# A change to a kernel

A Trainium2 kernel in raw Bass. Each change is traced through the code before it is run; then its result is given, and at the end why.

## The inputs

From the reference program:

~~~python
D_MODEL = 1024
BATCH = 1
SEQ = 2048
DEPTH = 1
D_MIX = D_MODEL
DN_WIDTH = D_MIX // 2
DN_HEADS = 4
DN_HEAD_DIM = DN_WIDTH // DN_HEADS
DN_CONV = 4
DN_CHUNK = 64
CF_WIDTH = D_MIX - DN_WIDTH
CF_KERNEL = 31
IN_COLS = 4 * DN_WIDTH + 2 * DN_HEADS + 2 * CF_WIDTH
N_GROUPS = 8
EXPERTS_PER_GROUP = 8
N_EXPERTS = N_GROUPS * EXPERTS_PER_GROUP
TOP_K = 2
D_EXPERT = D_MODEL // 2
MOE_BLOCK = 128
EPS = 1e-6
N_MOD = 6
kernel_name = "hybrid_deltanet_conformer_hmoe_block"
F32 = jnp.float32
_drawn_inputs = setup_inputs
def setup_inputs(seed: int = 0) -> dict:
    key = jax.random.key(seed)
    ks = jax.random.split(key, 32)
    L, D = DEPTH, D_MODEL
    nrm = lambda k, shape, s: jax.random.normal(k, shape, F32) * s
    gain = lambda k, shape: 1.0 + 0.02 * jax.random.normal(k, shape, F32)
    dt = jnp.exp(jax.random.uniform(ks[7], (L, DN_HEADS), F32) * (math.log(0.1) - math.log(1e-3)) + math.log(1e-3))
    return {
        "x": nrm(ks[0], (BATCH, SEQ, D), 1.0),
        "c": nrm(ks[1], (BATCH, D), 1.0),
        "w_ada": nrm(ks[2], (L, D, N_MOD * D), 0.5 * D ** -0.5),
        "b_ada": nrm(ks[3], (L, N_MOD * D), 0.02),
        "norm_pre_mix": gain(ks[4], (L, D)),
        "norm_post_mix": gain(ks[5], (L, D)),
        "w_in": nrm(ks[6], (L, D, IN_COLS), D ** -0.5),
        "dn_conv_w": nrm(ks[8], (L, DN_CONV, 3 * DN_WIDTH), DN_CONV ** -0.5),
        "dn_a_log": jnp.log(jax.random.uniform(ks[9], (L, DN_HEADS), F32, 1.0, 16.0)),
        "dn_dt_bias": dt + jnp.log(-jnp.expm1(-dt)),
        "dn_norm_w": gain(ks[10], (L, DN_HEAD_DIM)),
        "cf_pw1_b": nrm(ks[11], (L, 2 * CF_WIDTH), 0.02),
        "cf_dw_w": nrm(ks[12], (L, CF_KERNEL, CF_WIDTH), CF_KERNEL ** -0.5),
        "cf_dw_b": nrm(ks[13], (L, CF_WIDTH), 0.02),
        "cf_ln_w": gain(ks[14], (L, CF_WIDTH)),
        "cf_ln_b": nrm(ks[15], (L, CF_WIDTH), 0.02),
        "w_out": nrm(ks[16], (L, D_MIX, D), D_MIX ** -0.5),
        "norm_pre_ffn": gain(ks[17], (L, D)),
        "norm_post_ffn": gain(ks[18], (L, D)),
        "w_router_group": nrm(ks[19], (L, D, N_GROUPS), D ** -0.5),
        "b_router_group": nrm(ks[20], (L, N_GROUPS), 0.01),
        "w_router_expert": nrm(ks[21], (L, D, N_EXPERTS), D ** -0.5),
        "b_router_expert": nrm(ks[22], (L, N_EXPERTS), 0.01),
        "w_gate": nrm(ks[23], (L, N_EXPERTS, D, D_EXPERT), D ** -0.5),
        "w_up": nrm(ks[24], (L, N_EXPERTS, D, D_EXPERT), D ** -0.5),
        "w_down": nrm(ks[25], (L, N_EXPERTS, D_EXPERT, D), D_EXPERT ** -0.5),
    }
def setup_inputs(seed=0):
    import zlib
    import numpy as np
    out = dict(_drawn_inputs(seed))
    spreads = {}
    factors = {'cf_ln_b': 2.693, 'norm_post_ffn': 8.0, 'b_router_expert': 2.887}
    for name, (base, spread) in spreads.items():
        noise = np.random.default_rng([zlib.crc32(name.encode()), seed]).standard_normal(out[name].shape)
        drawn = base * np.exp(spread * noise) if base else spread * noise
        out[name] = __import__('jax').numpy.asarray(drawn.astype(out[name].dtype))
    for name, factor in factors.items():
        out[name] = (out[name] * factor).astype(out[name].dtype)
    return out
~~~

## The kernel

This version passes the check below. Parts that the changes do not touch are left out, as marked.

~~~python
import itertools
from contextlib import ExitStack
import numpy as np
import concourse.bass as bass
from concourse import mybir
from concourse.alu_op_type import AluOpType as ALU
P = 128
SEQ, D = 2048, 1024
NCH = SEQ // P
KD = D // P
HEADS, HD = 4, 128
DNW = HEADS * HD
CFW = D - DNW
CFG = CFW // P
DNT, CFT = 4, 31
QKVG = 3 * DNW // P
# ... lines 17 to 20 left out
NG, EPG = 8, 8
NE = NG * EPG
NR = NG + NE
DE = 512
KE = DE // P
EPS = 1e-6
ROOT_D = float(D) ** 0.5
# ... lines 28 to 43 left out
ADA = 6 * D // 512
ADA_FIRST = 4
PT = 32
# ... lines 47 to 53 stand in the diff
FORCED = float(1 << 18)
FIRST_RANK, LAST_RANK = GROUPS, NE - 1
F32, BF16, I32, U32 = mybir.dt.float32, mybir.dt.bfloat16, mybir.dt.int32, mybir.dt.uint32
# ... lines 57 to 63 left out
CH_LNW, CH_LNB = CH_DWB + CFG, CH_DWB + 2 * CFG
# ... lines 65 to 70 left out
R_COLS = R_RB + NR
# ... lines 72 to 89 left out
def over_cols(ap, n):
    return ap.unsqueeze(2).to_broadcast([ap.shape[0], ap.shape[1], n])
def over_heads(ap, n):
    return ap.unsqueeze(1).to_broadcast([ap.shape[0], n, ap.shape[1]])
def build_mixer(nc, t, r, dram):
    sems = []
    with ExitStack() as own:
        def sb(name, shape, dt=F32):
            return own.enter_context(nc.sbuf_tensor(name, shape, dt))
# ... lines 99 to 106 left out
        cv, qkvT, mixT = t.late[:, 0:QKVG, :], t.late[:, QKVG:2 * QKVG, :], t.late[:, 2 * QKVG:, :]
        cvf = sb("cvf", [P, CFG, P])
        glut_zn = sb("glut_zn", [P, CFG + HEADS, P])
        glut, zn, zg = glut_zn[:, 0:CFG, :], glut_zn[:, CFG:, :], sb("zg", [P, HEADS, HD])
        small = sb("small", [P, 104])
        h2n = sb("h2n", [P, D])
        sq = cv[:, 0:HEADS, :]
        x1 = sb("x1", [P, D])
# ... lines 115 to 123 left out
        M, S = sb("M", [P, HEADS, P]), sb("S", [P, HEADS, P])
# ... lines 125 to 133 left out
        (ss0, rs0, ss1, rs1, ss2, rs2, v0, v1, v2) = (small[:, n:n + 1] for n in range(9))
        ssn = small[:, 10:14]
        bal, en, e8 = small[:, 26:34], small[:, 34:42], small[:, 42:50]
        l4, sp4, g4 = small[:, 50:54], small[:, 54:58], small[:, 58:62]
# ... lines 138 to 143 stand in the diff
        lnv, lnr = sb("ln_variance", [P, 1]), sb("ln_rstd", [P, 1])
        lgs = sb("lgs", [P, NR])
        adab = sb("ada_bias", [P, 4 * KD])
# ... lines 147 to 149 left out
        pb = [h2n[:, 512 * u:512 * u + 512] for u in range(2)]
        bias, barow = x1[:, 0:512], x1[0:2 * KD, 512:512 + P]
        def ps(name, shape):
            return own.enter_context(nc.psum_tensor(name, shape, F32))
        wide = ps("wide_ps", [P, D])
        pj = [ps("pj0_ps", [P, 4, P]), ps("pj1_ps", [P, 4, P])]
        misc = ps("misc_ps", [P, 512])
# ... lines 157 to 159 left out
        pjf = [bank[:].rearrange("p a b -> p (a b)") for bank in pj]
        wideT = wide[:].rearrange("p (k c) -> p k c", k=KD)
        ada_part, ada_sum = wide[:, 0:512], wide[:, 512:1024]
        e_cn, e_col, e_rows, e_ids = pjf[1][:, 0:NE], pjf[1][0:NE, NE:NE + 1], pjf[1][:, P:P + 2 * NE], pjf[1][0:1, 2 * P:2 * P + 2]
        m_ssq, m_gate = misc[:, 0:8], misc[:, 8:16]
        m_mean, m_lnr, m_lg, m_var = misc[:, 128:256], misc[:, 256:384], misc[:, 384:384 + NR], misc[:, 40:41]
# ... lines 166 to 191 left out
        (mean_ps, xc_ready, xc_sq, var_ps, lnr_var, lnr_ready, lnd_ready, lnr_ps, cfn_ready, cf_ready) = map(sem, (
            "mean_ps", "xc_ready", "xc_sq", "var_ps", "lnr_var", "lnr_ready", "lnd_ready", "lnr_ps", "cfn_ready",
            "cf_ready"))
        (xr_loaded, mix_ps, mix_ss, mix_var, mix_rstd, mix_normed, x1_ready, x1_ss, x1_var, x1_rstd,
         h2n_ready, x1_out, h2n_out, h2T_ps, h2T_ready, lg_ps, lg_ready, lg_out, o_den, consts_set) = map(sem, (
            "xr_loaded", "mix_ps", "mix_ss", "mix_var", "mix_rstd", "mix_normed", "x1_ready", "x1_ss",
            "x1_var", "x1_rstd", "h2n_ready", "x1_out", "h2n_out", "h2T_ps", "h2T_ready", "lg_ps",
            "lg_ready", "lg_out", "o_den", "consts_set"))
        inverse_step = sem("inverse_step")
        choice_step, early_in = sem("choice_step"), sem("early_logits_in")
        params_in, rows_in, late_in, bias_in, vector_once, tensor_once, scalar_once = map(sem, (
# ... lines 203 to 210 stand in the diff
        wout_in = [sem("w_out_in0"), sem("w_out_in1")]
        ada_ps, part_read, sum_ps, sum_read, g2_out = map(sem, (
            "ada_ps", "ada_part_read", "ada_sum_ps", "ada_sum_read", "g2_out"))
# ... lines 214 to 219 left out
        x1d = dram["x1"].rearrange("(n p) d -> n p d", p=P)
        h2d = dram["h2"].rearrange("(n p) d -> n p d", p=P)
# ... lines 222 to 231 left out
        def _(sp):
            def load_x(j):
                sp.wait_ge(xnT_ps, j)
                sp.dma_start(xin[:], chunk(xd, j)).then_inc(x_loaded, 16)
            def load_xr(i):
# ... lines 237 to 242 stand in the diff
                sp.dma_start(chunk(x1d, i), x1[:]).then_inc(x1_out, 16)
                sp.wait_ge(h2n_ready, i + 1)
                sp.dma_start(chunk(h2d, i), h2n[:]).then_inc(h2n_out, 16)
                if isinstance(i, int) and i >= EARLY:
                    return
                sp.wait_ge(lg_ready, i + 1)
                sp.dma_start(chunk(dram["lg"], i), lgs[:]).then_inc(lg_out, 16)
# ... lines 250 to 267 left out
            for n in range(ADA_FIRST, ADA):
                load_ada(n)
            for u in range(2):
                sp.wait_ge(ada_ps, ADA - 1 + u)
                sp.dma_start(t.wout[:, 4 * u:4 * u + 4, :], dram["w_out"][:, 4 * u:4 * u + 4, :]).then_inc(wout_in[u], 16)
            sp.wait_ge(sum_read, ADA)
            sp.dma_start(dram["g2"], h2n[0:1, :]).then_inc(g2_out, 16)
# ... lines 275 to 281 left out
            sp.dma_start(t.c.lg[:, 0:EARLY, :], dram["lg"][0:EARLY].rearrange("t p e -> p t e")).then_inc(early_in, 16)
# ... lines 283 to 292 left out
            sp.wait_ge(*ONCE["first_ready"])
# ... lines 294 to 302 left out
        def _(pe):
            def ada(n):
                u, biased = slot_of(n), n // 2 in (2, 5)
                pe.wait_ge(wa_in[u], 16 if n < ADA_FIRST else 16 * (n // 2))
                pe.wait_ge(*ONCE["c_silu"])
                pe.wait_ge(part_read, n)
                for k in range(KD):
                    col = k % (P // PT) * PT
                    mm = pe.matmul(ada_part[col:col + PT, :], cact[:, k:k + 1].to_broadcast([P, PT]), wa[u][:, k, :],
                                   start=(k < P // PT), stop=(k >= P // PT and not (biased and col == 0)))
                if biased:
                    pe.wait_ge(bias_in, 16)
                    mm = pe.matmul(ada_part[0:PT, :], ident[:, n:n + 1].to_broadcast([P, PT]), bias, start=False, stop=True)
                mm.then_inc(ada_ps, 1)
            def ada_total(n):
                pe.wait_ge(part_read, n + 1)
                pe.wait_ge(sum_read, n)
                pe.wait_ge(*ONCE["selc_set"])
                pe.wait_ge(*ONCE["adab_set"])
                m, u = n // 2, n % 2
                if m < 2:
                    for k in range(4):
                        mm = pe.matmul(ada_sum[:, k:k + 1], pb[u][:, k * P:(k + 1) * P], selc[:], start=True, stop=True)
                elif m in (3, 4):
                    for k in range(KD):
                        mm = pe.matmul(ada_sum[rows(u), k:k + 1], pb[u].rearrange("p (q k) -> p k q", k=KD)[:, k, :],
                                       selc[:], start=True, stop=True)
                else:
                    mm = pe.matmul(ada_sum, selc[:].to_broadcast([P, P]), pb[u], start=True, stop=True)
                mm.then_inc(sum_ps, 1)
            def front_transposes(j):
# ... lines 334 to 336 left out
                for k in range(KD):
                    mm = pe.transpose(pj[1 - k // 4][:, k % 4, :], xin[:, k * P:(k + 1) * P], ident)
                mm.then_inc(xnT_ps, 1)
            def project(j, first, last):
                for g in range(first, last):
                    col, bank, written, reader, same = ITEMS[g // 4]
                    if isinstance(j, int) and j == 0 and g % 4 == 0:
# ... lines 344 to 348 left out
                    for k in range(KD):
                        mm = pe.matmul(pj[bank][:, g % 4, :], t.win[:, k, col + (g % 4) * P:col + (g % 4 + 1) * P],
# ... lines 351 to 353 left out
            def project_z(j, part):
                if isinstance(j, int) and j == 0:
# ... lines 356 to 517 left out
            def project_cf(i, begin, end):
                pe.wait_ge(cf_ready, i + 1)
                pe.wait_ge(mix_normed, i)
                for half, k in [(half, k) for half in range(2) for k in range(HEADS, KD)][begin:end]:
                    pe.matmul(wide[:, half * 512:(half + 1) * 512], mixT[:, k, :],
                              t.wout[:, k, half * 512:(half + 1) * 512], start=(k == HEADS), stop=False)
            def project_out(i, first, last):
                if first:
                    pe.wait_ge(cf_ready, i + 1)
                    pe.wait_ge(h2T_ready, i)
                else:
                    pe.wait_ge(oT_ready, i + 1)
# ... lines 530 to 535 stand in the diff
                                       t.wout[:, k, half * 512:(half + 1) * 512], start=(k == HEADS), stop=(k == HEADS - 1))
# ... lines 537 to 544 stand in the diff
            def router(i, lns, rows_T=mixT):
                pe.wait_ge(h2T_ready, i + 1)
                pe.wait_ge(cfn_ready, lns)
                for k in range(KD):
                    if isinstance(i, int) and i == NCH - 1 and k == KD // 2:
                        pe.wait_ge(*ONCE["h2T_late"])
# ... lines 551 to 562 stand in the diff
                    if n < ADA:
                        ada(n)
            BESIDE = (2, 2, 1, 1, 1, 1)
            def turn(i, before, front, ahead):
                j = i + 1
                if not (isinstance(i, int) and i == 0):
# ... lines 569 to 588 left out
                for l, groups in enumerate(BESIDE):
# ... lines 590 to 598 left out
                        ln_spread(i)
                    if front:
                        project(j, done, done + groups)
# ... lines 602 to 607 stand in the diff
                last_n(i)
                if front:
                    project(j, 19, 20)
# ... lines 611 to 623 left out
            def filled(n, wide_cols=False):
                for _ in range(n):
                    if wide_cols:
                        pe.matmul(pjf[0], ident, t.cst[:, C_UI:C_UI + 4, :], start=True, stop=True)
                    else:
                        pe.matmul(pj[0][:, 0, :], ident, t.cst[:, C_UI, :], start=True, stop=True)
            def early_counts():
                pe.wait_ge(*ONCE["early_tot"])
# ... lines 632 to 634 left out
            def first_rows():
                pe.wait_ge(*ONCE["picked"])
                for n in range(2):
                    pe.matmul(e_rows[:, n * NE:(n + 1) * NE], first_at[0:NE, n:n + 1].to_broadcast([NE, P]),
# ... lines 639 to 641 left out
            def last_turn(i):
# ... lines 643 to 646 left out
                filled(10)
                keys_on_state(i)
                first_transposes(i)
                filled(3)
                eliminate(i, 0)
                ln_mean(i)
                filled(3)
                eliminate(i, 1)
                filled(3)
                eliminate(i, 2)
                filled(3)
                eliminate(i, 3)
                ln_var(i)
                filled(3)
                eliminate(i, 4)
                filled(2)
# ... lines 663 to 670 left out
                head_transposes(i)
                project_cf(i, 6, 8)
                project_out(i, 0, HEADS)
# ... lines 674 to 682 stand in the diff
            pe.wait_ge(rows_in, 96)
            pe.matmul(ada_sum[:, 0:2 * KD], barow, ident[0:2 * KD, 0:2 * KD], start=True, stop=True).then_inc(tensor_once, 1)
            ada(0)
# ... lines 686 to 713 left out
        def _(act):
# ... lines 715 to 718 left out
            def front_hT(j, first=0, last=KD):
                act.wait_ge(xnT_ps, j + 1)
                act.wait_ge(z_ps, j)
                for k in range(first, last):
                    ins = act.activation(hT[:, k, :], pj[1 - k // 4][:, k % 4, :], ACT.Identity, bias=t.B1[:, k:k + 1],
                                         scale=t.A1[:, k:k + 1])
                if last == KD:
                    ins.then_inc(hT_ready, 1)
            def front_glu_a(j):
                act.wait_ge(cfa_ps, j + 1)
                act.wait_ge(halo_cf, j + 1)
                for g in range(CFG):
                    ins = act.activation(cfpre[:, g, CFT - 1:], pj[1][:, g, :], ACT.Identity, bias=t.halfb[:, g:g + 1], scale=0.5)
                ins.then_inc(cfa_evac, 1)
            def front_glu_b(j):
                act.wait_ge(cfb_ps, j + 1)
                act.wait_ge(glu_done, j)
                for g in range(CFG):
                    ins = act.activation(glut[:, g, :], pj[0][:, g, :], ACT.Tanh,
                                         bias=t.halfb[:, CFG + g:CFG + g + 1], scale=0.5)
                ins.then_inc(cfb_evac, 1)
            def front_qkv(j, n, written, evac):
# ... lines 741 to 743 left out
                bank = pj[1 - n % 2]
# ... lines 745 to 753 left out
            def front_gates(j):
# ... lines 755 to 758 left out
                act.activation(l4, e8[:, 4:8], ACT.Ln, bias=1.0).then_inc(ba_ln, 1)
# ... lines 760 to 787 left out
            def ln_act(i, first=0, last=CFG, routed=None):
                act.wait_ge(cfn_ready, i + 1)
                act.wait_ge(lg_ps, i if routed is None else routed)
                for g in range(first, last):
                    ins = act.activation(mixT[:, HEADS + g, :], xc[:, g, :], ACT.Silu,
                                         bias=t.chp[:, CH_LNB + g:CH_LNB + g + 1],
                                         scale=t.chp[:, CH_LNW + g:CH_LNW + g + 1])
# ... lines 795 to 813 left out
            def last_p_evac(i):
                act.wait_ge(p6_ps, i + 1)
                act.wait_ge(n6_ps, i)
                act.activation(P6[rows(1), :, :], b5[rows(1), 0:2, :].rearrange("p a (b c) -> p (a b) c", b=2),
                               ACT.Copy, scale=-1.0).then_inc(p6_ready, 1)
# ... lines 819 to 824 left out
            def heads(i):
                act.wait_ge(oT_ps, i + 1)
                act.copy(mixT[:, 0:HEADS, :], b7[:]).then_inc(oT_ready, 1)
            def mix_squares(i):
                act.wait_ge(mix_ps, i + 1)
                act.activation(junk[:], wide[:], ACT.Square, accum_out=ss1).then_inc(mix_ss, 1)
            def x1_squares(i):
                act.wait_ge(x1_ready, i + 1)
                act.activation(junk[:], x1[:], ACT.Square, accum_out=ss2).then_inc(x1_ss, 1)
# ... lines 834 to 856 stand in the diff
                key_squares(i)
                mix_squares(i - 1)
                first_evac(i)
# ... lines 860 to 883 left out
            def ada_turn(i, n):
                if isinstance(i, int) and i == 0:
                    ada_evac(n)
            def turn(i, before, front, ahead):
# ... lines 888 to 902 left out
                if before:
                    h2(i - 1)
# ... lines 905 to 935 left out
            def row(a, n):
                return dram["rows"][:, a:a + n].to_broadcast([P, n])
# ... lines 938 to 943 left out
            act.dma_start(t.rbias[:], row(R_RB, NR)).then_inc(rows_in, 16)
            act.wait_ge(*ONCE["bias_cleared"])
            act.dma_start(bias[0:ADA, :], dram["rows"][0, R_ADA:R_ADA + 6 * D].rearrange("(n c) -> n c", n=ADA)).then_inc(bias_in, 16)
# ... lines 947 to 954 left out
            act.wait_ge(sum_read, 3)
            front_hT(0, 0, KD // 2)
            ada_evac(3)
            act.wait_ge(sum_read, ADA_FIRST)
            front_hT(0, KD // 2, KD)
            act.dma_start(t.G1[:], row(R_NPM, D)).then_inc(late_in, 16)
            act.dma_start(t.wr[:], dram["w_r"]).then_inc(late_in, 16)
            act.wait_ge(*ONCE["params_set"])
# ... lines 963 to 972 left out
            front_hT(1)
            ada_evac(5)
# ... lines 975 to 980 stand in the diff
            last_turn(NCH - 1)
        @block.gpsimd
        def _(pool):
            def rsqrt_row(src, mid, dst, after, var, done, j):
                pool.wait_ge(after, j + 1)
                pool.tensor_tensor(mid, src, eps_d, ALU.add).then_inc(var, 1)
                pool.wait_ge(var, j + 1)
                pool.tensor_tensor(dst, mid, hp[:, 0:1], ALU.pow).then_inc(done, 1)
            def front_rstd(j):
                pool.wait_ge(xn_ready, j)
                rsqrt_row(ss0, v0, rs0, x_ss, x_var, x_rstd, j)
# ... lines 992 to 1048 left out
            def ln_rstd(i):
# ... lines 1050 to 1053 left out
                pool.tensor_tensor(lnd, ident, lnr[:].to_broadcast([P, P]), ALU.mult).then_inc(lnd_ready, 1)
# ... lines 1055 to 1074 left out
            pool.wait_ge(*ONCE["masks_set"])
            def turn(i, before, front, ahead):
                j = i + 1
                key_norms(i)
                if before:
                    rsqrt_row(ss1, v1, rs1, mix_ss, mix_var, mix_rstd, i - 1)
                key_scales(i)
                if before:
                    rsqrt_row(ss2, v2, rs2, x1_ss, x1_var, x1_rstd, i - 1)
# ... lines 1084 to 1096 left out
            def last_turn(i):
                key_norms(i)
                key_scales(i)
                rsqrt_row(ss1, v1, rs1, mix_ss, mix_var, mix_rstd, i - 1)
                first_gv(i)
                channel_sum(i)
                square_sum(i)
                rsqrt_row(ss2, v2, rs2, x1_ss, x1_var, x1_rstd, i - 1)
# ... lines 1105 to 1111 stand in the diff
            front_gU(0)
            front_z(0)
            front_EU(0)
# ... lines 1115 to 1120 left out
        def _(dve):
            def front_xn(j):
                dve.wait_ge(x_rstd, j + 1)
                dve.wait_ge(x_ss, j + 1)
                dve.tensor_scalar(xin[:], xin[:], rs0, ROOT_D, ALU.mult, ALU.mult).then_inc(xn_ready, 1)
# ... lines 1126 to 1238 left out
            def level_v(i, l):
                dve.wait_ge(el_ps, i * INV + l)
                dve.tensor_tensor(V[:].rearrange("p (b s) c -> p b s c", b=2),
                                  b56[:, :, 4 * BK:6 * BK].rearrange("p b (s c) -> p b s c", s=2),
                                  t.cst[:, C_LV + l, 0:BK].unsqueeze(1).unsqueeze(1).to_broadcast([P, 2, 2, BK]),
# ... lines 1244 to 1257 left out
            def gate(i):
                dve.wait_ge(o_rs, i + 1)
                dve.tensor_tensor(o1[:], o1[:], over_cols(orr, P), ALU.mult).then_inc(o_scaled, 1)
                dve.wait_ge(z_ready, i + 1)
# ... lines 1262 to 1289 stand in the diff
                ins.then_inc(choice_step, 1)
                dve.wait_ge(choice_step, choices[0])
            o2_ready, o_scaled = sem("o2_ready"), sem("o_scaled")
            def ada_read(n):
# ... lines 1294 to 1296 left out
                if m == 0:
                    ins = dve.tensor_tensor(t.B1[:, half], ada_sum[:, 0:4], adab[:, half], ALU.add)
                elif m == 1:
                    dve.tensor_tensor(t.A1[:, half], ada_sum[:, 0:4], adab[:, KD + 4 * u:KD + 4 * u + 4], ALU.add).then_inc(vector_once, 1)
                    dve.wait_ge(*ONCE[f"scale1_{u}"])
                    ins = dve.scalar_tensor_tensor(t.A1[:, half], t.A1[:, half], 1.0,
                                                   t.chp[:, CH_NPRE + 4 * u:CH_NPRE + 4 * u + 4], ALU.add, ALU.mult)
                elif m == 2:
                    dve.wait_ge(late_in, 32)
                    part = t.G1[:, 512 * u:512 * u + 512]
                    ins = dve.scalar_tensor_tensor(part, part, ROOT_D, ada_sum, ALU.mult, ALU.mult)
                elif m == 3:
                    ins = dve.tensor_tensor(t.B2[r, :], ada_sum[r, 0:KD], adab[r, 2 * KD:3 * KD], ALU.add)
                elif m == 4:
                    dve.tensor_tensor(t.A2[r, :], ada_sum[r, 0:KD], adab[r, 3 * KD:4 * KD],
                                      ALU.add).then_inc(vector_once, 1)
                    dve.wait_ge(*ONCE[f"scale2_{u}"])
                    ins = dve.scalar_tensor_tensor(t.A2[r, :], t.A2[r, :], 1.0, t.chp[r, CH_NFFN:CH_NFFN + KD],
                                                   ALU.add, ALU.mult)
                else:
                    ins = dve.tensor_copy(pb[u][0:1, :], ada_sum[0:1, :])
                ins.then_inc(sum_read, 1)
            def ada_turn(i, n):
                if isinstance(i, int) and i == 0:
                    ada_read(n)
            def turn(i, before, front, ahead):
# ... lines 1323 to 1327 left out
                if before:
                    post(i - 1)
                scaled_values(i)
                cf_rounds(i, FIRST_LATE if isinstance(i, int) and i == 0 else LATE, CFT)
# ... lines 1332 to 1334 left out
                if before:
                    h2(i - 1)
# ... lines 1337 to 1345 left out
                for l in range(1, INV):
# ... lines 1347 to 1349 left out
                    if l == 2:
                        ln_eps(i)
                    if l == 3:
# ... lines 1353 to 1358 stand in the diff
                    front_xn(i + 2)
                if front:
                    dn_conv(j, 0, q_evac)
# ... lines 1362 to 1374 left out
            def pick_first():
                dve.wait_ge(*ONCE["early_ps"])
# ... lines 1377 to 1381 left out
                dve.tensor_scalar(first_at[0:NE, :], first_pick[0:NE, :], first_rank[0:NE, :], None, ALU.is_equal).then_inc(vector_once, 1)
            def place_first():
                dve.wait_ge(*ONCE["picked_ps"])
                dve.wait_ge(*ONCE["picked"])
                dve.tensor_copy(r.first[:], e_ids).then_inc(vector_once, 1)
                dve.scalar_tensor_tensor(t.keyrow_at, e_rows[:, 0:NE], FORCED, t.rkc[:, 0:NE], ALU.mult, ALU.add)
                chosen(dve.scalar_tensor_tensor(t.keycol_at[0:NE, :], first_at[0:NE, 0:1], FORCED, t.rkc[0:NE, 2 * NE:], ALU.mult, ALU.add))
                dve.scalar_tensor_tensor(t.keyrow_at, e_rows[:, NE:2 * NE], -FORCED, t.keyrow_at, ALU.mult, ALU.add)
                dve.scalar_tensor_tensor(t.keycol_at[0:NE, :], first_at[0:NE, 1:2], -FORCED, t.keycol_at[0:NE, :], ALU.mult, ALU.add)
# ... lines 1391 to 1397 stand in the diff
                scaled_values(i)
                cf_rounds(i, LAST_LATE, CFT)
# ... lines 1400 to 1403 left out
                post_scaled(i - 1)
# ... lines 1405 to 1407 left out
                post_added(i - 1)
# ... lines 1409 to 1412 left out
                h2(i - 1)
                early = slice(0, EARLY)
                dve.wait_ge(early_in, 32)
                choose_group(dve, chosen, t.c, early)
                output(i)
                gate(i)
# ... lines 1419 to 1430 stand in the diff
            dve.wait_ge(params_in, 32)
            dve.tensor_reduce(selc[:], ident[:, 0:P:PT], AXX, ALU.add).then_inc(vector_once, 1)
# ... lines 1433 to 1437 left out
            dve.tensor_copy(t.cst[rows(1), C_LV + LEVELS - 1, 0:BK], t.cst[rows(1), C_ID, BK:P]).then_inc(vector_once, 1)
            dve.wait_ge(*ONCE["masks_placed"])
            dve.tensor_copy(DN0[:, :, BK:P], over_heads(identb, HEADS))
            kept = t.cst[:, C_LV:C_LV + INV, 0:BK]
            dve.tensor_tensor(kept, over_heads(identb, INV), kept, ALU.subtract).then_inc(vector_once, 1)
            front_xn(0)
            dve.tensor_scalar(t.halfb[:], t.chp[:, CH_CFB:CH_CFB + 2 * CFG], 0.5, None, ALU.mult)
            dve.wait_ge(*ONCE["adab_ps"])
            dve.tensor_copy(adab[:, 0:2 * KD], ada_sum[:, 0:2 * KD]).then_inc(vector_once, 1)
            dve.wait_ge(*ONCE["adab_set"])
# ... lines 1448 to 1452 left out
            dve.wait_ge(*ONCE["decay_exp"])
            dve.tensor_scalar(t.nega[:], t.gaterow[:, 0:HEADS], -1.0, None, ALU.mult).then_inc(vector_once, 1)
            for n in range(1, ADA_FIRST):
                ada_read(n)
            dve.wait_ge(*ONCE["params_set"])
# ... lines 1458 to 1472 left out
            ada_read(4)
            cf_rounds(0, 13, 16)
# ... lines 1475 to 1480 stand in the diff
            turn(NCH - 2, True, True, False)
            last_turn(NCH - 1)
# ... lines 1483 to 1498 left out
def routing_programs(r, t, dram):
    def sem(name):
        return t.ctx.enter_context(t.nc.semaphore(name))
    big, small = [0], [0]
# ... lines 1503 to 1515 left out
    def in_row(*shape, dt=F32):
        return view(r.G2, small, shape, dt)
# ... lines 1518 to 1567 left out
    def route_gpsimd(pool):
# ... lines 1569 to 1571 left out
        for row, (narrow, half, wide) in ((widths, (QB, HB, P - QB)), (recips, (128.0, 64.0, 128.0 / 3)), (least, (1.0, 1.0, 1.0)),
                                          (lane_of, (AT_WIDTH, 2 * AT_WIDTH, 3 * AT_WIDTH + AT_ROW))):
            long, short = in_groups(row)
            pool.memset(long[:, :, 0], float(wide))
# ... lines 1576 to 1602 left out
        pool.indirect_dma_start(out=r.xg[:], out_offset=None, in_=dram["h2"],
                                in_offset=bass.IndirectOffsetOnAxis(ap=r.tok[:, 0:1], axis=0),
                                bounds_check=SEQ - 1, oob_is_err=False).then_inc(r.x_in, 16)
    def route_scalar(act):
# ... lines 1607 to 1612 left out
        for a, places in enumerate(ACT_AT):
            own_turns = [(a * len(places) + m, PIECE * a + n) for m, n in enumerate(places)]
            for m, n in own_turns:
                act.activation(away[:, m, :], srow[:], ACT.Abs, bias=stepf[:, n // NCH, n % NCH:n % NCH + 1],
                               scale=-1.0).then_inc(step_away, 1)
            for m, n in own_turns:
                act.wait_ge(step_away, m + 1)
                act.activation(stepoh[:, n, :], away[:, m, :], ACT.Relu, bias=idf[:, n // NCH, n % NCH:n % NCH + 1],
                               scale=negid[:, n // NCH, n % NCH:n % NCH + 1]).then_inc(step_act, 1)
    def route_tensor(pe):
# ... lines 1623 to 1628 left out
        pe.matmul(nr, ncol[0:NE, :].to_broadcast([NE, P]), perm[0:NE, :], start=True, stop=True)
# ... lines 1630 to 1642 left out
        for n in range(BUSY_TABLE):
# ... lines 1644 to 1654 left out
        for n in range(BUSY_FIRST):
            pe.matmul(busy[:], t.cst[:, C_ID, :], t.cst[:, C_UI:C_UI + 4, :], start=True, stop=True)
    def route_vector(dve):
# ... lines 1658 to 1728 left out
        then(dve.tensor_tensor(W.rearrange("p t e g -> p t g e"), V[:],
                               ohg.unsqueeze(3).to_broadcast([P, NCH, NG, EPG]), ALU.mult))
# ... lines 1731 to 1777 left out
def build_experts_and_combine(nc, r, t, dram):
    with ExitStack() as own:
        def sb(name, shape, dt=F32):
            return own.enter_context(nc.sbuf_tensor(name, shape, dt))
# ... lines 1782 to 1812 left out
        x1 = [home[:, n, :] for home in x1_homes for n in range(home.shape[1])]
# ... lines 1814 to 1822 left out
        x1d = dram["x1"].rearrange("(n p) d -> p n d", p=P)
# ... lines 1824 to 1835 left out
        def _(sp):
# ... lines 1837 to 1873 left out
            sp.dma_start(G2[:], dram["g2"].to_broadcast([P, D])).then_inc(g2_in, 16)
            sp.dma_start(npf, dram["rows"][:, R_NPF:R_NPF + D].to_broadcast([P, D])).then_inc(g2_in, 16)
# ... lines 1876 to 1887 left out
        def _(pool):
# ... lines 1889 to 1891 left out
            def gather(s):
# ... lines 1893 to 1897 left out
                pool.indirect_dma_start(out=xg[:], out_offset=None, in_=dram["h2"],
# ... lines 1899 to 1926 left out
        def _(pe):
# ... lines 1928 to 1947 left out
            def hid_transposes(s):
                pe.wait_ge(hid_ready, s + 1)
                pe.wait_ge(hidT_ready, 2 * s)
                hv = hs[:].rearrange("p (q k) -> p k q", k=KE)
                for k in range(KE):
                    mm = pe.transpose(hp[:, k, :], hv[:, k, :], ident)
# ... lines 1954 to 1970 left out
            for n in range(BUSY_ROWS):
# ... lines 1972 to 1992 left out
            for n in range(BUSY_LAST):
# ... lines 1994 to 2006 left out
        def _(act):
            def x_evac(s):
                act.wait_ge(xT_ps, 2 * (s + 1))
                act.wait_ge(up_done, s)
                for k in range(KD):
                    ins = act.activation(xT[:, k, :], xp[k // 4][:, k % 4, :], ACT.Identity,
                                         bias=t.B2[:, k:k + 1], scale=t.A2[:, k:k + 1])
                ins.then_inc(xT_ready, 1)
            def x_evac_first():
                act.wait_ge(xT_ps, 1)
                for k in range(KD // 2):
                    ins = act.activation(xT[:, k, :], xp[0][:, k, :], ACT.Identity, bias=t.B2[:, k:k + 1], scale=t.A2[:, k:k + 1])
# ... lines 2019 to 2042 left out
            def weigh(a):
                for k in range(2):
                    act.activation(diags[a % 4][k], ident, ACT.Identity, scale=r.wts[:, ON_PE[a], k:k + 1]).then_inc(diag_set, 1)
            def weigh_row(b):
                n = IN_ROWS[b]
                act.wait_ge(y_in[n], 16)
                act.activation(yy[n][:, 0, :], yy[n][:, 0, :], ACT.Identity, scale=r.wts[:, n, 0:1]).then_inc(weighted, 1)
# ... lines 2050 to 2068 left out
        def _(dve):
            route_vector(dve)
            dve.wait_ge(xT_ps, 2)
            for k in range(KD // 2, KD):
                ins = dve.tensor_scalar(xT[:, k, :], xp[1][:, k % 4, :], t.A2[:, k:k + 1], t.B2[:, k:k + 1], ALU.mult, ALU.add)
# ... lines 2074 to 2084 left out
            dve.scalar_tensor_tensor(G2[:], G2[:], ROOT_D, npf, ALU.mult, ALU.mult).then_inc(g2_scaled, 1)
# ... lines 2086 to 2097 left out
            for n in range(NCH):
# ... lines 2099 to 2105 left out
                dve.scalar_tensor_tensor(yy[n][:, 0, :], yy[n][:, 1, :], crs[:, n:n + 1], x1[n], ALU.mult,
# ... lines 2107 to 2109 left out
def row_tiles(scratch, *sizes):
    ends = list(itertools.accumulate(sizes))
    assert ends[-1] <= EARLY * NR
    return [scratch[:, end - n:end] for n, end in zip(sizes, ends)]
def choice_tiles(scratch):
# ... lines 2115 to 2127 left out
    c.lg = part(NCH, NR)
# ... lines 2129 to 2140 left out
def choose_group(dve, then, c, at, shifted=None):
    n = at.stop - at.start
    G = c.lg[:, at, 0:NG]
    E = c.lg[:, at, NG:NR].rearrange("p t (g e) -> p t g e", g=NG)
    then(dve.tensor_reduce(c.gm[:, at], G, AXX, ALU.max))
    ins = dve.tensor_tensor(c.ge[:, at], G, over_cols(c.gm[:, at], NG), ALU.subtract)
# ... lines 2147 to 2149 left out
    then(dve.tensor_tensor(c.W[:, at].rearrange("p t e g -> p t g e"), E,
                           c.ohg[:, at].unsqueeze(3).to_broadcast([P, n, NG, EPG]), ALU.mult))
    then(dve.tensor_reduce(c.sel[:, at], c.W[:, at], AXX, ALU.add))
def choose_experts(dve, then, c, at, gap_ready=None):
# ... lines 2154 to 2159 left out
    ins = dve.tensor_tensor(c.ew[:, at], c.m2[:, at], c.m1[:, at], ALU.subtract)
# ... lines 2161 to 2163 left out
    then(dve.tensor_tensor(c.W[:, at], c.ohg[:, at].unsqueeze(3).to_broadcast([P, n, NG, EPG]),
                           c.sel2[:, at].unsqueeze(2).to_broadcast([P, n, NG, EPG]), ALU.mult))
def build(nc, dram):
    with ExitStack() as ctx:
        def sb(where, name, shape, dt=F32):
            return where.enter_context(nc.sbuf_tensor(name, shape, dt))
# ... lines 2170 to 2172 left out
        t.A2, t.B2 = sb(ctx, "A2", [P, KD]), sb(ctx, "B2", [P, KD])
# ... lines 2174 to 2186 left out
        with ExitStack() as mix:
            t.A1, t.B1 = sb(mix, "A1", [P, KD]), sb(mix, "B1", [P, KD])
            t.chp = sb(mix, "chp", [P, CH_COLS])
            t.G1 = sb(mix, "G1", [P, D])
            t.dnn = sb(mix, "dnn", [P, HD])
# ... lines 2192 to 2197 stand in the diff
            t.late = t.home[:, WIN_COLS + WOUT_COLS:].rearrange("p (g c) -> p g c", c=P)
            build_mixer(nc, t, r, dram)
        r.ids, r.tok, r.wts = t.c.ids.bitcast(U32), t.c.tok.bitcast(U32), t.c.wts
# ... lines 2201 to 2224 left out
def kernel(**inputs):
# ... lines 2226 to 2239 left out
    w_r = np.concatenate([a["w_router_group"][0], a["w_router_expert"][0]], axis=1).reshape(P, KD, NR)
# ... lines 2241 to 2250 left out
    for n, shape, dt in (("x1", (SEQ, D), F32), ("h2", (SEQ, D), F32), ("y", (2 * SEQ, D), F32),
                         ("lg", (NCH, P, NR), F32), ("g2", (1, D), F32), ("table", (P * (STEPS + 2), 1), U32)):
# ... lines 2253 to 2257 left out
~~~

## The check

Each version is built for the chip and then run in the instruction-level simulator with its race detector on. The run must end, and the outputs must be finite and agree with the reference within bounds. A version can fail by a data race, a semaphore race, a deadlock, NaN or inf, wrong values, a read of memory that it has not written, or a refusal by the build. The simulator fills memory that was never written with NaN and refuses most reads of bytes that still belong to an earlier tile. The race detector takes semaphore waits and drains, with what follows from them, as order. Queue order serves between TensorE's matmuls and transposes, except in the row-tile case below; on another engine it does not order a compute instruction's write after an earlier compute instruction's read, whatever the distance. It also counts as data races, when nothing orders them, two engines on one PSUM bank and 32-partition quadrant, reads included; two matmuls from different row tiles of one tiling mode into one bank and quadrant; and two Pool instructions in which different Q7 cores both read or both write the same 16 partitions, the cores being counted from each operand's start partition. A wait on an engine's compute instruction covers its earlier compute instructions. Most reads of SBUF or PSUM bytes last written under another tensor's name are refused, padding included.

## Change 1, to the kernel above

~~~diff
--- before.py
+++ after.py
@@ -47,7 +47,7 @@
 RANK_BITS, STEP_BITS, WIDTH_BITS = 11, 7, 2
 AT_STEP, AT_WIDTH, AT_ROW = 1 << RANK_BITS, 1 << (RANK_BITS + STEP_BITS), 1 << (RANK_BITS + STEP_BITS + WIDTH_BITS)
 FREE_ROW = 1 << 14
-BUSY_TABLE, BUSY_FIRST, BUSY_ROWS, BUSY_LAST = 8, 5, 2, 10
+BUSY_TABLE, BUSY_FIRST, BUSY_ROWS, BUSY_LAST = 8, 5, 1, 10
 SCRATCH = "Internal"
 WIN_COLS, WOUT_COLS, LATE_COLS = KD * IN_COLS, KD * D, 2 * QKVG * P + KD * P
 SLOT = 3 * KD * DE
@@ -138,6 +138,7 @@
         beta, ex = small[:, 62:66], small[:, 70:78]
         oss, orr = small[:, 82:86], small[:, 86:90]
         eps_d = small[:, 90:91]
+        v2_last, rs2_last = small[:, 91:92], small[:, 92:93]
         bar = small[:, 96:104]
         hp = sb("half_pow", [P, 8])
         scr = sb("scr", [P, 4])
@@ -203,8 +204,8 @@
             "params_in", "rows_in", "late_params_in", "bias_in", "vector_once", "tensor_once", "scalar_once"))
         ONCE = {name: (signal, n + 1) for signal, names in (
             (vector_once, ("bias_cleared", "selc_set", "masks_placed", "masks_set", "adab_set", "params_set", "scale1_0", "scale1_1",
-                           "scale2_0", "scale2_1", "early_tot", "picked", "first_ready", "h2T_late")),
-            (tensor_once, ("adab_ps", "early_ps", "picked_ps")), (scalar_once, ("c_silu", "decay_exp")))
+                           "scale2_0", "scale2_1", "router_set", "early_tot", "picked", "first_ready", "h2T_late")),
+            (tensor_once, ("adab_ps", "shift_ps", "early_ps", "picked_ps")), (scalar_once, ("c_silu", "decay_exp")))
             for n, name in enumerate(names)}
         wa_in = [sem(f"w_ada_in{n}") for n in range(ADA_FIRST)]
         win_in = [sem(f"w_in_in{n}") for n in range(6)]
@@ -237,6 +238,7 @@
                 sp.wait_ge(x1_out, 16 * i)
                 sp.wait_ge(x1_rstd, i)
                 sp.wait_ge(h2n_ready, i)
+                sp.wait_ge(h2T_ps, i)
                 sp.dma_start(x1[:], chunk(xd, i)).then_inc(xr_loaded, 16)
             def stores(i):
                 sp.wait_ge(x1_ready, i + 1)
@@ -530,6 +532,7 @@
                 if isinstance(i, int) and i == 0:
                     pe.wait_ge(wout_in[1 if first else 0], 16)
                     pe.wait_ge(sum_read, ADA)
+                    pe.wait_ge(*ONCE["router_set"])
                 for half in range(2):
                     for k in range(first, last):
                         mm = pe.matmul(wide[:, half * 512:(half + 1) * 512], mixT[:, k, :],
@@ -537,8 +540,8 @@
                 if not first:
                     mm.then_inc(mix_ps, 1)
             def router_transposes(i):
-                pe.wait_ge(h2n_ready, i + 1)
-                hv = h2n[:].rearrange("p (q k) -> p k q", k=KD)
+                pe.wait_ge(x1_ready, i + 1)
+                hv = x1[:].rearrange("p (q k) -> p k q", k=KD)
                 for k in range(KD):
                     mm = pe.transpose(wideT[:, k, :], hv[:, k, :], ident)
                 mm.then_inc(h2T_ps, 1)
@@ -551,12 +554,17 @@
                     mm = pe.matmul(m_lg, rows_T[:, k, :], t.wr[:, k, :], start=(k == 0), stop=(k == KD - 1))
                 mm.then_inc(lg_ps, 1)
             def router_transposes_aside(i):
-                pe.wait_ge(h2n_ready, i + 1)
+                pe.wait_ge(x1_ready, i + 1)
                 pe.wait_ge(z_evac, NCH)
-                hv = h2n[:].rearrange("p (q k) -> p k q", k=KD)
+                hv = x1[:].rearrange("p (q k) -> p k q", k=KD)
                 for k in range(KD):
                     mm = pe.transpose(pj[k // 4][:, k % 4, :], hv[:, k, :], ident)
                 mm.then_inc(h2T_ps, 1)
+            def shift_logits():
+                pe.wait_ge(sum_read, ADA)
+                for k in range(KD):
+                    mm = pe.matmul(ada_sum[:, 0:NR], t.B2[:, k:k + 1].to_broadcast([P, P]), t.wr[:, k, :], start=(k == 0), stop=(k == KD - 1))
+                mm.then_inc(tensor_once, 1)
             def ada_turn(i, n):
                 if isinstance(i, int) and i == 0:
                     ada_total(n - 1)
@@ -602,6 +610,8 @@
                     done += groups
                     if before and l == 2:
                         router(i - 1, i + 1)
+                    if isinstance(i, int) and i == 0 and l == 4:
+                        shift_logits()
                 last_p(i)
                 if front:
                     project(j, 18, 19)
@@ -674,9 +684,8 @@
                 early_counts()
                 router(i - 1, i + 1, glut_zn)
                 first_rows()
-                filled(2, True)
                 router_transposes(i)
-                filled(2, True)
+                filled(4)
                 router(i, i + 1)
             pe.wait_ge(params_in, 32)
             pe.wait_ge(consts_set, 1)
@@ -834,23 +843,20 @@
             def h2(i, first=0, last=KD):
                 act.wait_ge(h2T_ps, i + 1)
                 for k in range(first, last):
-                    ins = act.activation(mixT[:, k, :], wideT[:, k, :], ACT.Identity, bias=t.B2[:, k:k + 1],
-                                         scale=t.A2[:, k:k + 1])
+                    ins = act.activation(mixT[:, k, :], wideT[:, k, :], ACT.Identity, scale=t.A2d[:, k:k + 1])
                 if last == KD:
                     ins.then_inc(h2T_ready, 1)
             def h2_half(i):
                 act.wait_ge(h2T_ps, i + 1)
                 for k in range(KD // 2):
-                    ins = act.activation(mixT[:, k, :], wideT[:, k, :], ACT.Identity, bias=t.B2[:, k:k + 1],
-                                         scale=t.A2[:, k:k + 1])
+                    ins = act.activation(mixT[:, k, :], wideT[:, k, :], ACT.Identity, scale=t.A2d[:, k:k + 1])
                 ins.then_inc(h2T_ready, 1)
             def h2_aside(i, first, last):
                 act.wait_ge(h2T_ps, i + 1)
                 act.wait_ge(glu_done, NCH)
                 act.wait_ge(z_ready, NCH)
                 for k in range(first, last):
-                    ins = act.activation(glut_zn[:, k, :], pj[k // 4][:, k % 4, :], ACT.Identity, bias=t.B2[:, k:k + 1],
-                                         scale=t.A2[:, k:k + 1])
+                    ins = act.activation(glut_zn[:, k, :], pj[k // 4][:, k % 4, :], ACT.Identity, scale=t.A2d[:, k:k + 1])
                 if last == KD:
                     ins.then_inc(h2T_ready, 1)
             def last_turn(i):
@@ -975,6 +981,7 @@
             front_decays(0)
             turn(0, False, True, True)
             act.wait_ge(sum_read, ADA)
+            act.wait_ge(*ONCE["router_set"])
             with act.Fori(1, NCH - 2) as i:
                 turn(i, True, True, True)
             turn(NCH - 2, True, True, False)
@@ -1105,7 +1112,7 @@
                 ln_rstd(i)
                 head_rstd(i)
                 rsqrt_row(ss1, v1, rs1, mix_ss, mix_var, mix_rstd, i)
-                rsqrt_row(ss2, v2, rs2, x1_ss, x1_var, x1_rstd, i)
+                rsqrt_row(ss2, v2_last, rs2_last, x1_ss, x1_var, x1_rstd, i)
             front_rstd(0)
             pool.wait_ge(*ONCE["params_set"])
             front_rstd(1)
@@ -1262,28 +1269,35 @@
                 dve.wait_ge(o_scaled, i + 1)
                 dve.tensor_tensor(o1[:], o1[:], zg[:], ALU.mult).then_inc(o_gated, 1)
             def post_scaled(i):
-                dve.wait_ge(mix_rstd, i + 1)
+                dve.wait_ge(mix_ss, i + 1)
                 dve.wait_ge(h2n_out, 16 * i)
-                dve.wait_ge(h2T_ps, i)
-                dve.scalar_tensor_tensor(h2n[:], wide[:], rs1, t.G1[:], ALU.mult, ALU.mult).then_inc(mix_normed, 1)
+                dve.tensor_tensor(h2n[:], wide[:], t.G1[:], ALU.mult).then_inc(mix_normed, 1)
             def post_added(i):
                 dve.wait_ge(mix_normed, i + 1)
+                dve.wait_ge(mix_rstd, i + 1)
                 dve.wait_ge(xr_loaded, 16 * (i + 1))
-                dve.tensor_tensor(x1[:], x1[:], h2n[:], ALU.add).then_inc(x1_ready, 1)
+                dve.scalar_tensor_tensor(x1[:], h2n[:], rs1, x1[:], ALU.mult, ALU.add).then_inc(x1_ready, 1)
             def post(i):
                 post_scaled(i)
                 post_added(i)
-            def h2(i):
+            def h2(i, rstd=rs2):
                 dve.wait_ge(x1_rstd, i + 1)
                 dve.wait_ge(x1_ready, i + 1)
-                dve.tensor_scalar(h2n[:], x1[:], rs2, ROOT_D, ALU.mult, ALU.mult).then_inc(h2n_ready, 1)
+                dve.tensor_scalar(h2n[:], x1[:], rstd, ROOT_D, ALU.mult, ALU.mult).then_inc(h2n_ready, 1)
+            def router_parts():
+                dve.wait_ge(*ONCE["shift_ps"])
+                dve.wait_ge(sum_read, ADA)
+                dve.tensor_scalar(t.A2d[:], t.A2[:], ROOT_D, None, ALU.mult)
+                dve.tensor_tensor(t.rbias[:], t.rbias[:], ada_sum[:, 0:NR], ALU.add).then_inc(vector_once, 1)
             def logits(i):
                 dve.wait_ge(lg_ps, i + 1)
                 dve.wait_ge(lg_out, 16 * i)
-                dve.tensor_tensor(lgs[:], m_lg, t.rbias[:], ALU.add).then_inc(lg_ready, 1)
-            def logits_kept(i):
+                dve.wait_ge(x1_rstd, i + 1)
+                dve.scalar_tensor_tensor(lgs[:], m_lg, rs2, t.rbias[:], ALU.mult, ALU.add).then_inc(lg_ready, 1)
+            def logits_kept(i, rstd):
                 dve.wait_ge(lg_ps, i + 1)
-                dve.tensor_tensor(t.c.lg[:, i, :], m_lg, t.rbias[:], ALU.add).then_inc(lg_ready, 1)
+                dve.wait_ge(x1_rstd, i + 1)
+                dve.scalar_tensor_tensor(t.c.lg[:, i, :], m_lg, rstd, t.rbias[:], ALU.mult, ALU.add).then_inc(lg_ready, 1)
             choices = [0]
             def chosen(ins):
                 choices[0] += 1
@@ -1353,6 +1367,8 @@
                         ln_scale(i)
                     if l == 4 and before:
                         logits(i - 1)
+                    if l == 5 and isinstance(i, int) and i == 0:
+                        router_parts()
                     if front:
                         cf_rounds(j, ROUNDS[l - 1], ROUNDS[l])
                 if ahead:
@@ -1391,7 +1407,7 @@
             def h2_half(i):
                 dve.wait_ge(h2T_ps, i + 1)
                 for k in range(KD // 2, KD):
-                    ins = dve.tensor_scalar(mixT[:, k, :], wideT[:, k, :], t.A2[:, k:k + 1], t.B2[:, k:k + 1], ALU.mult, ALU.add)
+                    ins = dve.tensor_scalar(mixT[:, k, :], wideT[:, k, :], t.A2d[:, k:k + 1], None, ALU.mult)
                 ins.then_inc(vector_once, 1)
             def last_turn(i):
                 keys(i)
@@ -1419,12 +1435,13 @@
                 choose_experts(dve, chosen, t.c, early)
                 dve.tensor_reduce(t.c.tot, t.c.W[:, early].rearrange("p t g e -> p (g e) t"), AXX, ALU.add).then_inc(vector_once, 1)
                 pick_first()
-                post(i)
+                post_scaled(i)
+                logits_kept(i - 1, rs2)
+                post_added(i)
                 place_first()
-                logits_kept(i - 1)
-                h2(i)
                 h2_half(i)
-                logits_kept(i)
+                h2(i, rs2_last)
+                logits_kept(i, rs2_last)
             LATE, FIRST_LATE, LAST_LATE = 27, 20, 30
             ROUNDS = (1, 5, 8, 12, 14, 16)
             dve.memset(bias, 0.0).then_inc(vector_once, 1)
@@ -1475,6 +1492,7 @@
             ada_read(5)
             cf_rounds(0, 16, FIRST_LATE)
             turn(0, False, True, True)
+            dve.wait_ge(*ONCE["router_set"])
             dve.wait_ge(g2_out, 16)
             with dve.Fori(1, NCH - 2) as i:
                 turn(i, True, True, True)
@@ -2192,6 +2210,7 @@
             t.gaterow, t.babias = sb(mix, "gaterow", [P, 2 * HEADS]), sb(mix, "babias", [P, 2 * HEADS])
             t.nega, t.halfb = sb(mix, "nega", [P, HEADS]), sb(mix, "halfb", [P, 2 * CFG])
             t.rbias = sb(mix, "rbias", [P, NR])
+            t.A2d = sb(mix, "A2_root_d", [P, KD])
             t.wr = sb(mix, "wr", [P, KD, NR])
             t.win = t.home[:, 0:WIN_COLS].rearrange("p (k c) -> p k c", k=KD)
             t.wout = t.home[:, WIN_COLS:WIN_COLS + WOUT_COLS].rearrange("p (k c) -> p k c", k=KD)
~~~

### Trace

1. Hunks in order.
- `BUSY_ROWS` goes 2→1. Columns 91 and 92 of `small` become `v2_last, rs2_last`.
- `ONCE` gains `router_set` (vector_once 11) and `shift_ps` (tensor_once 2).
- SP `load_xr(i)` gains `h2T_ps >= i`.
- PE: `project_out(0)` waits for `router_set`; both router transposes read `x1` after `x1_ready`; `shift_logits` is new and writes `ada_sum[:, 0:NR]` in the second bank of `wide`; in the last turn the fillers move.
- ACT: `h2`, `h2_half` and `h2_aside` scale by `t.A2d` with no bias, and `router_set` is waited before the loop.
- Pool: the last rsqrt writes `v2_last`/`rs2_last`.
- DVE: `post_scaled` no longer needs `rs1` or `h2T_ps`; `post_added` multiplies by `rs1`; `router_parts`, the two logits forms and the last turn's order change; `router_set` is waited before the loop.
- `A2_root_d`, [P, 8], is allocated.

2. Algebra. Before: h2n = x1·rs2·ROOT_D, mixT = A2·h2nT + B2, and logits = mixT·wr + rbias. Now: mixT = A2·ROOT_D·x1T, and logits = rs2·(mixT·wr) + (rbias + B2·wr). `rs2` belongs to the token, and m_lg has tokens on partitions, so it is a valid [P,1] scalar. `w_r` is reshaped (P, KD, NR) and the transpose uses "p (q k) -> p k q", so row q·8+k sits at partition q, slice k, as in `B2[:, k]`. The broadcast of B2 gives every output row the same sum. In the mixer, (wide·G1)·rs1 + x1 equals the old result. `h2n` is still stored with rs2·ROOT_D. Only rounding differs.

3. `x1` as PE operand. Who overwrites it? `load_xr(i)` waits `x1_out 16*i`, `x1_rstd i`, `h2n_ready i`, and now `h2T_ps i`. For i=1 the transposes of chunk 0 give h2T_ps=1; for i=15 the aside transposes of chunk 14 give 15. That closes write-after-read against PE, ACT squares, DVE `h2` and the store.

4. Could the new SP wait deadlock? The transposes of i-1 need `x1_ready i`, which needs `xr_loaded 16*i`, that is load_xr(i-1), already issued. The aside also needs `z_evac 16`, fed by the front of chunk 15, whose x load does not follow from load_xr(15). SP's exact loop order is left out; no printed dependency forms a cycle.

5. `h2n` reuse. `post_scaled(i)` dropped `h2T_ps i`, but PE no longer reads h2n there. Its earlier users are the store (`h2n_out 16*i`) and, for i=0, `pb`, whose uses end before sum_read 12, plus the g2 store covered by `wait_ge(g2_out, 16)`. `h2(i)` overwrites h2n after `post_added(i)` read it; `x1_ready i+1` orders these.

6. `wide` banks. `post_scaled(i)` reads after `mix_ss i+1`, which follows ACT's whole read and `mix_ps`. The transposes into wideT wait `x1_ready i+1`, which covers both DVE's read and, through mix_ss, ACT's. No two engines meet in a bank. For the aside into `pj`, `x1_ready 15` still covers all DVE work of turn 14, and ACT's through `mix_squares(14)`; `z_evac 16` remains. ACT lines between there and x1_squares are partly left out.

7. `rs1` is now read later, in `post_added(i)`. Does Pool overwrite it too early? Pool writes the next rs1 only after `rsqrt_row(ss2, …, i)`, which waited `x1_ss i+1`, itself behind `x1_ready i+1`. In the last turn the same row for i-1 precedes the ss1 row of i. ss1 is rewritten by ACT after mix_ps; in a middle turn this lies behind `h2T_ready`, thus x1_ready, and in the last turn behind the aside's wait on PE's queue. `post_added` waits mix_rstd, so Pool's read of ss1 is covered.

8. `rs2` is read later by `logits(i-1)` at l==4 of turn i. Pool's next rs2 waits x1_ss i+1, thus post_added(i), a later DVE instruction whose completion covers the logits read. In the last turn, Pool uses `rs2_last`, so rs2 of chunk 14 stays. `h2(i, rs2_last)` and `logits_kept(i, rs2_last)` wait `x1_rstd 16`. Columns 91–92 do not overlap any printed slice (eps_d 90, bar 96:104); some slice definitions are left out.

9. `shift_logits` inputs. B2 is complete at sum_read 12. Is `t.wr` loaded? PE has no printed direct late_in wait here, but `ada_read(4)` waits `late_in 32`, which is G1 plus wr at 16 each, and sum_read 12 follows it. `ada_sum` was last read by ada_read(11), also covered. A region start at k=0 clears the bank, and no other group is open there: ada_part is the other bank. The output is 72 columns, legal.

10. `router_parts` waits shift_ps (2) and sum_read 12, so A2's same-engine read-after-write is closed. rbias came by rows_in, seen by PE before adab_ps, which DVE awaited. One PSUM operand, legal. The increment covers the earlier A2d write. `project_out(0)` waits router_set before touching wide, so the read of ada_sum is closed. ACT and DVE wait it before their loops; turn 0 has before=False and reads neither A2d nor the new rbias.

11. Does turn 0 deadlock? PE at the end of l=4 waits sum_read 12, so the totals through 11 must be issued by PE by l=4 and read by DVE before its l=5 `router_parts`. The calls of `ada_turn` are left out. `project_out` already required sum_read 12 in this turn. DVE reaches l=5 needing only PE's l=4 elimination, issued before shift_logits in that iteration if the omitted order is usual. This stays unproved.

12. Counters. vector_once: scale2_1=10, router_set=11, early_tot=12, picked=13, first_ready=14, h2T_late=15. The last turn issues tot, pick_first, place_first, h2_half in that order. tensor_once: adab 1, shift 2, early 3, picked 4, matching PE's order.

13. Last turn. DVE: post_scaled(15), logits_kept(14), post_added(15), place_first, h2_half, h2, logits_kept(15). logits_kept(14) needs lg_ps 15; PE issues router(14) before `first_rows`, needing early_tot (already given) and ACT's h2_aside. No cycle. PE's router(15) overwrites m_lg after x1_ready 16, which covers logits_kept(14). first_rows waits `picked`, given before. `filled(4)` writes pj[0], whose ACT reads ended by h2T_ready 15, while place_first reads pj[1]: separate banks. h2_half writes mixT 4..7 after h2T_ps 16, behind PE's project_out reads.

14. Activation Identity with scale only appears in `weigh`, so that form is accepted. A2d adds 32 bytes per partition; the SBUF total cannot be formed.

15. Weighing: the riskiest new access is PE's read of x1, closed by `sp.wait_ge(h2T_ps, i)`; the late rs2 read is closed by post_added's position after logits. The remaining doubt is the hidden `ada_turn` placement against l==4. The printed lines show no fault, so the forecast is that it passes.

Verdict before the run: it passes the check (chance of passing: 80 in 100).

### Result

The version passed the check. It also gave the right result on a Trainium2 chip.

## Why change 1 passed

A near version failed with a data race:

~~~text
PsumBankConflict: PSUM bank conflict (core 0): PE WRITE(misc_ps) and the earlier DVE READ(misc_ps) both use PSUM bank 4, partitions 0-31, and nothing orders them: the earlier instruction is DVE instruction #3432 and engine PE is only synchronized with DVE instructions through #3422.
[cut]
~~~

From that version to this one:

~~~diff
--- before.py
+++ after.py
@@ -1435,10 +1435,10 @@
                 choose_experts(dve, chosen, t.c, early)
                 dve.tensor_reduce(t.c.tot, t.c.W[:, early].rearrange("p t g e -> p (g e) t"), AXX, ALU.add).then_inc(vector_once, 1)
+                pick_first()
                 post_scaled(i)
-                pick_first()
+                logits_kept(i - 1, rs2)
                 post_added(i)
                 place_first()
                 h2_half(i)
-                logits_kept(i - 1, rs2)
                 h2(i, rs2_last)
                 logits_kept(i, rs2_last)
~~~

The easiest place to break is the last turn's read of chunk 14's logits. `m_lg` is a slice of `misc`, and PE's `router(i, i + 1)` for chunk 15 overwrites it. Nothing in `router` waits for `lg_ready`. The order comes from DVE's sequence: `logits_kept(i - 1, rs2)` stands before `post_added(i)`, whose instruction increments `x1_ready`, and `router_transposes(i)` begins with `pe.wait_ge(x1_ready, i + 1)`. A wait on an engine's compute instruction covers its earlier compute instructions, so the read is closed before PE's next write to that bank.

The near version put `logits_kept(i - 1, rs2)` after `h2_half(i)`. The printed code then gives `post_added(i)`, five instructions of `place_first`, four of `h2_half`, then the logits read: ten later. That matches DVE #3432 against PE synchronised through #3422, so #3422 is likely `post_added` and the PE write likely the first matmul of `router(i, i + 1)`. Even the `h2T_late` wait, placed at `k == KD // 2`, names an increment before that read. The two orders of `pick_first` and `post_scaled` do not bear on this. The rules are the stated checker rules: a wait covers earlier instructions, and two engines on one bank and quadrant need order. The PSUM page makes this collision real on the chip.

The trace in hindsight. The forecast was right. Step 13 decided it: "PE's router(15) overwrites m_lg after x1_ready 16, which covers logits_kept(14)". The near version's message confirms that this order carries the case. Step 15 ranked the read of `x1` as riskiest; the near run shows the `misc` bank was the tighter place. Step 11 rested on left-out `ada_turn` calls, step 4 on SP's unprinted loop order, and steps 6, 7 and 8 partly on left-out lines; the pass settles those doubts for the checker. The chip run gave the right result; other timings are not run.

To carry over. When a PSUM read has no wait of its own before the bank's next matmul and a change reorders one engine's calls, find the increment the writer waits for and check that the read is issued before it.
